# A change to a kernel

A Trainium2 kernel in raw Bass. Each change is traced through the code before it is run; then its result is given, and at the end why.

## The inputs

From the reference program:

~~~python
D_MODEL = 2048
BATCH = 1
SEQ = 256
DEPTH = 2
CTX_LEN = 256
GRID_W = 64
Q_BLOCK = 128
ROPE_THETA = 10000.0
EPS = 1e-6
GQA_HEADS = 8
GQA_KV_HEADS = 2
GQA_GROUP = GQA_HEADS // GQA_KV_HEADS
GQA_HEAD_DIM = 128
GQA_WIDTH = GQA_HEADS * GQA_HEAD_DIM
MLA_HEADS = 8
MLA_NOPE_DIM = 128
MLA_ROPE_DIM = 64
MLA_QK_DIM = MLA_NOPE_DIM + MLA_ROPE_DIM
MLA_V_DIM = 128
MLA_Q_RANK = 512
MLA_KV_RANK = 512
MLA_WIDTH = MLA_HEADS * MLA_V_DIM
D_MIX = GQA_WIDTH + MLA_WIDTH
IN_SIZES = (GQA_WIDTH, GQA_KV_HEADS * GQA_HEAD_DIM, GQA_KV_HEADS * GQA_HEAD_DIM, GQA_WIDTH,
            MLA_Q_RANK, MLA_KV_RANK, MLA_ROPE_DIM, MLA_WIDTH)
D_IN = GQA_WIDTH + 2 * GQA_KV_HEADS * GQA_HEAD_DIM + GQA_WIDTH + MLA_Q_RANK + MLA_KV_RANK + MLA_ROPE_DIM + MLA_WIDTH
D_POOL = D_MODEL // 2
D_ATTN = D_MODEL // 2
D_MIX_2 = D_POOL + D_ATTN
POOL_WINDOWS = (2, 4, 8, 16)
N_POOL_GROUPS = len(POOL_WINDOWS)
POOL_GROUP = D_POOL // N_POOL_GROUPS
DIFF_HEAD_DIM = 64
ROPE_BASE = 10000.0
def setup_inputs(seed=0):
    out = dict(first_inputs(seed))
    for name, value in second_inputs(seed + 1).items():
        if name != "x":
            out[name + "_2"] = value
    return out
def setup_inputs(seed=0):
    import zlib
    import numpy as np
    out = dict(_drawn_inputs(seed))
    spreads = {}
    factors = {'ctx': 3.554,
     'b_ada': 8.0,
     'norm_g': 8.0,
     'q_gain': 8.0,
     'k_gain': 8.0,
     'cq_gain': 8.0,
     'ckv_gain': 8.0,
     'w_uq': 3.374,
     'norm_w_2': 3.827,
     'pool_scale_2': 5.988,
     'q_norm_w_2': 8.0,
     'k_norm_w_2': 8.0,
     'lambda_q1_2': 3.451,
     'lambda_k1_2': 8.0,
     'lambda_k2_2': 7.483,
     'subln_w_2': 35.187}
    for name, (base, spread) in spreads.items():
        noise = np.random.default_rng([zlib.crc32(name.encode()), seed]).standard_normal(out[name].shape)
        drawn = base * np.exp(spread * noise) if base else spread * noise
        out[name] = __import__('jax').numpy.asarray(drawn.astype(out[name].dtype))
    for name, factor in factors.items():
        out[name] = (out[name] * factor).astype(out[name].dtype)
    return out
~~~

## The kernel

This version passes the check below. Parts that the changes do not touch are left out, as marked.

~~~python
# ... lines 1 to 4 stand in the diff
P = 128
D = 2048
KC = D // P
S = 256
T = 2 * S
HEADS = 8
HD = 128
KV_HEADS = 2
# ... lines 13 to 15 left out
LAYERS = 4
# ... lines 17 to 19 left out
PAD = 8
# ... lines 21 to 24 left out
GF = 256
ADA_UNIT = 2048
ADA_ROWS = 3 * D // P
ADA_BLOCKS = 3 * D // 512
ADA_FIRST = 8
ADA_QUADS = LAYERS * ADA_BLOCKS
ADA_RING = 6
OPEN_UNITS = 4 * (ADA_FIRST + 1)
ADA_SPANS = ((0, 2),) + tuple((layer, part) for layer in range(1, LAYERS) for part in range(3))
# ... lines 34 to 39 left out
BY_QUARTER = tuple((j, s) for s in range(4) for j in range(2))
PAIRED = ((0, 0), (1, 0), (0, 1), (1, 1), (0, 2), (0, 3), (1, 2), (1, 3))
IN_TURN = tuple((j, s) for j in range(2) for s in range(4))
LAT = slice(S, T)
# ... lines 44 to 49 stand in the diff
                        "knorm", "att", "qk", "sub", "perm", "step", "xsq"), 0)
    def add(kind, **kw):
# ... lines 52 to 60 stand in the diff
        at["ada"] += ada
        at["sq"] += sum(1 for h in range(2 * pairs) if squares(name, h))
        if evac in ("copy", "res"):
            at["fd"] += 2 * pairs
        else:
            at["fa"] += 2 * pairs
            at["tfull"] += 2 * pairs
        if evac == "res":
            at["xsq"] += 2 * pairs - 1
        if sub:
            at["sub"] += HEADS
    def attention(layer, comps, scale, slots, both, wide=False):
# ... lines 73 to 82 left out
    def all_stages(groups):
        return {4 * g + s: (kind, j, s) for g, (kind, j) in groups.items() for s in range(4)}
# ... lines 85 to 88 left out
    at["ada"] += ADA_FIRST
    for layer in range(LAYERS):
        both = layer % 2 == 0
        toks = ALL if both else LAT
        if layer > 0:
            add("root", layer=layer)
# ... lines 95 to 113 stand in the diff
                at["root"] += 1
                at["apply"] += RC
            count_ranks()
            for name, groups, t, turn in (("cq", [("QN", g, "feat") for g in range(4)]
                                           + [("QR", g, "feat") for g in range(2)], toks, ()),
                                          ("ckv", [("KN", g, "feat") for g in range(4)]
                                           + [("VM", g, "tok") for g in range(4)], ALL,
                                           (("KR", 0), ("QR", 0), ("QR", 1), ("QR", 2), ("QR", 3)))):
                add("short", name=name, layer=layer, toks=t, evac=groups, turn=turn,
                    ranks="ckv" if name == "cq" else None)
                at["slot"] += len(groups)
                at["group"] += len(groups)
                at["fd"] += len(groups)
                at["perm"] += len(turn)
                if name == "cq":
# ... lines 129 to 150 stand in the diff
    phases[-1]["end"] = dict(at)
    return phases
def squares(name, group):
    return name in ("q", "k") or (name == "kv" and group == 0)
def build(nc, dram, out):
    PH = plan_phases()
    SLOTS = PH[-1]["end"]["slot"]
    ctx = ExitStack()
    with ctx:
        cursor = [(nc.sbuf_base + 31) // 32 * 32]
        def place(name, shape, dt=F32, at=None):
# ... lines 162 to 184 left out
        Q = place("mix_a", [P, HEADS, T])
        G = place("mix_b", [P, HEADS, T])
# ... lines 187 to 190 left out
        ada_w = place("ada_w", [P, 2, ADA_UNIT])
# ... lines 192 to 205 left out
        pool_v = place("pool_values", [P, 2, PAD + S + PAD])
# ... lines 207 to 220 left out
        B = ctx.enter_context(nc.psum_tensor("turned", [P, 512], F32))
        AD = ctx.enter_context(nc.psum_tensor("modulation", [P, 512], F32))
        def sem(name):
            return ctx.enter_context(nc.semaphore(name))
        raw_landed = [sem(f"raw_landed{i}") for i in range(RAW)]
        ada_landed = [sem(f"ada_landed{i}") for i in range(ADA_RING)]
        high_done, low_done = sem("high_done"), sem("low_done")
        slot_used = sem("slot_used")
# ... lines 229 to 231 left out
        ada_used, ada_rowed = sem("ada_used"), sem("ada_rowed")
        ada_col, ada_ready = sem("ada_col"), sem("ada_ready")
# ... lines 234 to 245 left out
        tr_done, pt_done, o_done, o_read = sem("tr_done"), sem("pt_done"), sem("o_done"), sem("o_read")
        sub_sq, sub_sum, sub_root, sub_normed = sem("sub_sq"), sem("sub_sum"), sem("sub_root"), sem("sub_normed")
        y_high, y_low = sem("y_high"), sem("y_low")
# ... lines 249 to 252 left out
        ends = {e: sem(f"phase_end_{e}") for e in ("pe", "act", "dve")}
        own_act, own_dve, own_pool = sem("own_act"), sem("own_dve"), sem("own_pool")
        block = ctx.enter_context(nc.Block())
# ... lines 256 to 263 stand in the diff
            if pi > 0 and (ph["kind"] in HANDED or ph.get("sync")):
                for s in ends.values():
                    eng.wait_ge(s, pi)
        def rounds(ph, body):
            for i in range(ph["pairs"]):
                body(i)
        def columns_ready(layer, parts):
            return ADA_FIRST if layer == 0 and parts == 2 else \
                ADA_FIRST + ADA_SPANS.index((layer, parts - 1)) + 1
        def span_of(quad):
            return (quad - ADA_FIRST) // 4, (quad - ADA_FIRST) % 4
        FREE = []
        na = nd = 2
        for ph in PH:
# ... lines 278 to 288 left out
        for ph in PH:
# ... lines 290 to 299 left out
        for ph in PH:
# ... lines 301 to 306 left out
        for e, layer in enumerate(sorted(v[0] for v in SWAPS.values())):
            SWAP_DMAS.append(SWAP_DMAS[-1] + (2 if layer < 2 else 8))
        PARTS, n_parts = [], 0
        for ph in PH:
# ... lines 311 to 328 left out
        swapped = pool_s[:, :, 0:S]
        def opens(ph, i):
# ... lines 331 to 343 stand in the diff
                split(PH[pi + 1]["at"]["slot"] + beside[t])
        def slot_plan(ph, i):
            if opens(ph, i):
                return BY_QUARTER
            return PAIRED if ph["ahead"] and i == 0 else IN_TURN
# ... lines 349 to 363 left out
        def _(sp):
            ws, was = dram["w_slots"], dram["ada_slots"]
            def slot(n):
                if n >= RAW:
                    sp.wait_ge(slot_used, n - RAW + 1)
                sp.dma_start(raw[:, n % RAW, :], ws[n, :, :]).then_inc(raw_landed[n % RAW], 16)
                if n in SWAPS:
                    swap(*SWAPS[n])
            def swap(layer, kind, j, e):
                sp.wait_ge(freed_dve, GROUP_FREED[e])
                if kind == "k":
                    sp.wait_ge(k_normed, KNORMS[e] + 1)
                if e > 0:
                    sp.wait_ge(roped, e)
                buf = {"q": (Q, G), "k": (kb, k2)}[kind][layer // 2]
                half = 64 if layer < 2 else 16
                for p in range(0, P, half):
                    sp.dma_start(swapped[p:p + half, :, :], buf[p ^ half:(p ^ half) + half, 2 * j:2 * j + 2, LAT]
# ... lines 382 to 395 stand in the diff
                            sp.dma_start(consts.ap(), dram["consts"]).then_inc(const_in, 16)
                            sp.dma_start(xT[:, :, :], dram["x0"]).then_inc(x_in, 16)
                            for c in range(4):
                                for half in range(2):
                                    for u in range(8 * c + 4 * half, 8 * c + 4 * half + 4):
                                        unit(u)
# ... lines 402 to 406 left out
                            for u in range(4 * ADA_FIRST, OPEN_UNITS):
                                unit(u)
# ... lines 409 to 420 stand in the diff
                        slot(at["slot"] + k)
        @block.gpsimd
        def _(pool):
# ... lines 424 to 430 left out
            for ph in PH:
# ... lines 432 to 435 left out
                for n_tile, t in enumerate((6, 7, 4, 5, 2, 3, 0, 1)):
# ... lines 437 to 439 left out
                    pool.wait_ge(freed_dve, 2 + ph["at"]["fd"] + n_tile // 2 + 1)
                    own()
                    step(nc.gpsimd.tensor_copy(pool_v[:, seg, PAD:PAD + S], v))
                    src, dst, width = pool_v, pool_s, 1
                    while width < w:
# ... lines 445 to 448 left out
                        src, dst, width = dst, src, 2 * width
# ... lines 450 to 456 left out
                    nc.gpsimd.tensor_tensor(v, dst[:, seg, 0:S], v, ALU.subtract).then_inc(pooled, 1)
                    pool.wait_ge(pooled, 8 * (ph["layer"] - 2) + n_tile + 1)
# ... lines 459 to 461 left out
        def _(act):
            own_n = [0]
            def high(n):
# ... lines 465 to 467 left out
                if n >= SPL:
                    act.wait_ge(slot_used, n - SPL + 1)
                nc.scalar.copy(whi[:, n % SPL, :], raw[:, n % RAW, :]).then_inc(high_done, 1)
            def row_copy(b, units):
                if b > 0:
                    act.wait_ge(ada_col, b)
                act.wait_ge(ada_used, units)
                nc.scalar.copy(ada_row, (quad_bank(b) if b < ADA_FIRST else AD)[:, :]).then_inc(ada_rowed, 1)
# ... lines 476 to 478 left out
            def take_squares(complete, half, n, count):
                act.wait_ge(slot_used, complete)
                if count > 0:
                    act.wait_ge(sums_done, count)
                    if KNORMS[count]:
                        act.wait_ge(k_normed, KNORMS[count])
                nc.scalar.activation(tmp[:, 0:2, 0:n], M[:, 2 * half:2 * half + 2, 0:n],
                                     ACT.Square).then_inc(squared, 1)
            def rank_side(ph, k):
# ... lines 488 to 490 left out
                toks, raw_c, high_c, _, sq, root, mean, sums = rank_places(ph)
                w = toks.stop - toks.start
                if k == 0:
                    act.wait_ge(t_free, 1 + at["tfull"])
                    act.wait_ge(ada_col, ADA_FIRST + span_of(at["ada"])[0])
# ... lines 496 to 502 left out
                if k == 3:
                    for t in range(RC):
                        act.wait_ge(scaled, at["apply"] + t + 1)
                        nc.scalar.copy(high_c[:, t, :], raw_c[:, t, :]).then_inc(part_high, 1)
# ... lines 507 to 589 left out
            def sub_side(ph, k):
# ... lines 591 to 594 left out
                if k % 2:
                    act.wait_ge(sub_sum, ph["at"]["sub"] + t + 1)
                    mean_and_root(tmp[:, 3, 0:w], tmp[:, 2, 0:w], SC[:, 0, 0:w], 1.0 / HD).then_inc(sub_root, 1)
                    return
                if t == 0:
                    act.wait_ge(o_read, ph["at"]["att"])
                if ph["at"]["sub"] + t > 0:
                    act.wait_ge(sub_normed, ph["at"]["sub"] + t)
                nc.scalar.activation(tmp[:, 2, 0:w], G[:, t, toks], ACT.Square).then_inc(sub_sq, 1)
# ... lines 604 to 609 left out
            for pi, ph in enumerate(PH):
                at, kind = ph["at"], ph["kind"]
                handed_over(pi, act)
                if kind == "start":
# ... lines 614 to 617 left out
                    for c in range(2):
                        nc.scalar.copy(stat[:, 7, c:c + 1], sc32[:, c, 0:1]).then_inc(freed_act, 1)
                elif kind == "root":
                    x_root(ph["layer"])
                elif kind == "apply" and ph["name"] == "ada":
                    layer = ph["layer"]
                    act.wait_ge(ada_ready, columns_ready(layer, 2))
# ... lines 625 to 627 left out
                    if layer == 2:
                        act.wait_ge(x_final, KC)
                        act.dma_start(dram["x_scratch"], xT[:, :, LAT]).then_inc(x_out, 16)
                elif kind == "linear":
                    n0, par0 = at["slot"], at["group"] % 2
                    n = ph["toks"].stop - ph["toks"].start
                    def evac(i, j):
# ... lines 635 to 638 left out
                        if ph["evac"] == "res" and ph["layer"] == 1:
# ... lines 640 to 642 left out
                            for t in range(2):
# ... lines 644 to 647 left out
                                    act.wait_ge(x_tile, 2 * ph["layer"] + t + 1)
# ... lines 649 to 651 left out
                                dst = gained[:, t, :] if g == 0 else tmp[:, 4, t * S:(t + 1) * S]
# ... lines 653 to 656 left out
                            act.wait_ge(x_tile, 2 * ph["layer"] + 1)
# ... lines 658 to 661 left out
                        act.wait_ge(slot_used, n0 + 8 * i + 4 * (j + 1))
# ... lines 663 to 665 left out
                    def round_(i):
# ... lines 667 to 669 left out
                        for k in range(8):
                            if 8 * i + k >= ph["ahead"]:
                                high(n0 + 8 * i + k + 1)
                            if k == evac_slot(ph, i):
                                evac(i, 0)
                            head_side(ph, 8 * i + k)
# ... lines 676 to 685 stand in the diff
                    for k in range(len(ph["evac"]) if kind == "short" else 2):
                        high(at["slot"] + k + 1)
                        att_side(ph, at["slot"] + k)
                        rank_side(ph, k)
                elif kind == "attn":
                    a = ph["att"]
# ... lines 692 to 697 left out
                elif kind == "ysplit":
# ... lines 699 to 706 left out
                    for t in range(2 * HEADS):
                        src = (Q if t < HEADS else G)[:, t % HEADS, ph["toks"]]
                        nc.scalar.copy(hh[:, t, ph["toks"]], src).then_inc(y_high, 1)
# ... lines 710 to 719 left out
            act.wait_ge(x_out, 16 * LAYERS)
        @block.vector
        def _(dve):
# ... lines 723 to 734 left out
            def ada_columns(b):
                dve.wait_ge(ada_col, b + 1)
                src = quad_bank(b)[:, 0:16].rearrange("p (m c) -> p m c", m=4)
                dst = adaT[:, :, :].rearrange("p (b m) c -> p b m c", m=4)
# ... lines 739 to 742 left out
                last.then_inc(ada_ready, 1)
            def span_columns(span):
                dve.wait_ge(ada_col, ADA_FIRST + span + 1)
                layer, part = ADA_SPANS[span]
                r = layer * ADA_ROWS + part * KC
                src = AD[:, 0:64].rearrange("p (m b c) -> p b m c", m=4, b=4)
                dst = adaT[:, r:r + KC, :].rearrange("p (b m) c -> p b m c", m=4)
                bias = adaB[:, r:r + KC].rearrange("p (b m) -> p b m", m=4)
                for c in range(4):
                    last = nc.vector.tensor_tensor(dst[:, :, :, c], src[:, :, :, c], bias, ALU.add)
                last.then_inc(ada_ready, 1)
# ... lines 754 to 764 left out
            def rank_side(ph, k):
# ... lines 766 to 768 left out
                toks, raw_c, high_c, low_c, _, root, mean, _ = rank_places(ph)
# ... lines 770 to 923 left out
            def att_weights(a, s, ring, t0):
# ... lines 925 to 934 left out
                else:
# ... lines 936 to 939 left out
                    nc.vector.scalar_tensor_tensor(p0, tmp[:, t0 + (c0 + 1) % ring, 0:nk], r1, p0,
                                                   ALU.mult, ALU.add).then_inc(p_done, 1)
            def att_output(a, s, o):
                h, q0, _ = a["steps"][s]
                dve.wait_ge(o_done, a["at0"] + s + 1)
                if a["wide"]:
                    g = G[:, h, q0:q0 + P]
                    nc.vector.tensor_tensor(g, o, g, ALU.mult).then_inc(o_read, 1)
                else:
                    dst = (Q if a["comps"] == 1 else G)[:, h, q0:q0 + P]
                    nc.vector.tensor_copy(dst, o).then_inc(o_read, 1)
# ... lines 951 to 962 left out
            def sub_side(ph, k):
# ... lines 964 to 967 left out
                dve.wait_ge(sub_root, ph["at"]["sub"] + t + 1)
# ... lines 969 to 974 left out
            for pi, ph in enumerate(PH):
# ... lines 976 to 983 left out
                elif kind == "root":
                    layer = ph["layer"]
                    dve.wait_ge(ada_ready, columns_ready(layer, 2))
# ... lines 987 to 1009 left out
                elif kind == "linear":
                    n0, par0, toks = at["slot"], at["group"] % 2, ph["toks"]
                    n = toks.stop - toks.start
# ... lines 1013 to 1019 stand in the diff
                        half = (par0 + j) % 2
                        ps = M[:, 2 * half:2 * half + 2, :]
                        g = i * 2 + j
                        complete = n0 + 8 * i + group_end(ph, i, j)
                        if ph["evac"] == "copy":
                            if squares(ph["name"], g):
                                dve.wait_ge(squared, at["sq"] + g + 1)
                            else:
                                dve.wait_ge(slot_used, complete)
                            gain = None
                            if ph["mode"] == "tok" or (ph["mode"] == "kv" and j == 1):
                                v, gv = (v2, g) if ph["mode"] == "tok" else (vb, 0)
                                dst = v[:, :, :].rearrange("p t (g f) -> p t g f", f=GF)[:, :, gv, :]
                                ps = ps.rearrange("p b (h f) -> p (b h) f", f=GF)
                            else:
                                buf = {"Q": Q, "G": G, "KV": kb, "K2": k2, "C": craw}[ph["dst"]]
                                dst = buf[:, :, :].rearrange("p (g t) n -> p g t n", t=2)[:, 3 - g if ph["name"] == "pool_v" else g + ph["off"], :, toks]
                                ps = ps[:, :, 0:n]
                                gain = {"q": ("q_gain", "q_norm"), "kv": ("k_gain",) * 2,
                                        "k": ("k_norm",) * 2}.get(ph["name"])
                            if gain:
                                c = COL[gain[layer // 2]] + layer % 2
                                gain = cols[:, c:c + 1]
                            nc.vector.tensor_scalar(dst, ps, gain if gain is not None else 1.0, None,
# ... lines 1044 to 1049 stand in the diff
                            for t in range(2):
                                for st in ((0, 1) if n == T else (1,)):
                                    c = 2 * (layer // 2) + st
# ... lines 1053 to 1063 left out
                            if layer < LAYERS - 1 and g < 2 * ph["pairs"] - 1:
# ... lines 1065 to 1071 left out
                                else:
                                    done.then_inc(x_squared, 1)
                                    dve.wait_ge(x_squared, 6 * layer + g)
                                    nc.vector.tensor_tensor(tmp[:, 2:4, :], tmp[:, 2:4, :], sq,
                                                            ALU.add).then_inc(x_summed, 1)
                            if layer == 1 and g < 2 * ph["pairs"] - 1:
                                dve.wait_ge(x_gained, 2 * g + 2)
                                if g > 0:
                                    if g > 1:
                                        dve.wait_ge(x_gain_sum, g - 1)
                                    nc.vector.tensor_tensor(gained, gained,
                                                            tmp[:, 4, :].rearrange("p (t n) -> p t n", t=2),
                                                            ALU.add).then_inc(x_gain_sum, 1)
                        else:
                            dve.wait_ge(freed_act, 2 + at["fa"] + g + 1)
                            if ph["sub"]:
                                dve.wait_ge(sub_normed, at["sub"] + 2 * g + 2)
                            dst = (Q if ph["dst"] == "Q" else G)[:, :, :].rearrange(
                                "p (g t) n -> p g t n", t=2)[:, g, :, toks]
                            tp = tmp[:, 0:2, 0:n]
                            if ph["evac"] == "silu":
                                nc.vector.tensor_scalar(dst, tp, 1.0, None, ALU.mult).then_inc(t_free, 1)
                            else:
                                nc.vector.tensor_tensor(dst, dst, tp, ALU.mult).then_inc(t_free, 1)
                    def round_(i):
# ... lines 1097 to 1099 left out
                        for k in range(8):
                            if 8 * i + k >= ph["ahead"]:
                                low(n0 + 8 * i + k + 1)
                            if k == evac_slot(ph, i):
                                evac(i, 0)
                            head_side(ph, 8 * i + k)
# ... lines 1106 to 1113 stand in the diff
                    toks, layer = ph["toks"], ph["layer"]
                    n = toks.stop - toks.start
                    for k, (name, g, mode) in enumerate(ph["evac"]):
                        low(at["slot"] + k + 1)
                        rank_side(ph, k)
                        if 1 <= k <= len(ph["turn"]):
                            turn, j = ph["turn"][k - 1]
# ... lines 1121 to 1124 left out
                            rotate(x, B[:, None, 0:S], tmp[:, 2:3, 0:S], ropeB, 1).then_inc(turned, 1)
                        half = (at["group"] + k) % 2
                        ps = M[:, 2 * half:2 * half + 2, :]
                        dve.wait_ge(slot_used, at["slot"] + k + 1)
                        if mode == "tok":
                            dst = vm[:, :, g * GF:(g + 1) * GF]
                            ps = ps.rearrange("p b (h f) -> p (b h) f", f=GF)
                        else:
                            buf = {"QN": qn, "QR": qr, "KN": kn}[name]
                            dst, ps = buf[:, 2 * g:2 * g + 2, toks], ps[:, :, 0:n]
                        nc.vector.tensor_copy(dst, ps).then_inc(freed_dve, 1)
                elif kind == "kr":
# ... lines 1137 to 1140 left out
                    dve.wait_ge(slot_used, at["slot"] + 2)
                    nc.vector.tensor_copy(krb[:, 0, :], M[:, 2 * half, :]).then_inc(freed_dve, 1)
                elif kind == "mix":
                    toks = ALL if ph["layer"] % 2 == 0 else LAT
                    n = toks.stop - toks.start
                    for k in range(2):
                        low(at["slot"] + k + 1)
                        for e in range(2):
# ... lines 1149 to 1152 left out
                            for t in range(2):
                                c = COL["pool_scale"] + 8 * (ph["layer"] - 2) + 2 * pg + t
                                last = nc.vector.tensor_scalar(Q[:, 2 * pg + t, toks], M[:, 2 * half + t, 0:n],
                                                               cols[:, c:c + 1], None, ALU.mult)
                            last.then_inc(freed_dve, 1)
# ... lines 1158 to 1164 stand in the diff
                            att_max(a, s + 1, 4)
                            att_weights(a, s, 4, 0)
                            att_weights(a, s + 1, 4, 0)
# ... lines 1168 to 1170 left out
                elif kind == "ysplit":
                    for t in range(2 * HEADS):
                        src = (Q if t < HEADS else G)[:, t % HEADS, ph["toks"]]
                        dve.wait_ge(y_high, 2 * HEADS * ph["layer"] + t + 1)
                        nc.vector.tensor_tensor(hl[:, t, ph["toks"]], src, hh[:, t, ph["toks"]].bitcast(F32),
                                                ALU.subtract).then_inc(y_low, 1)
# ... lines 1177 to 1180 left out
        def _(pe):
# ... lines 1182 to 1186 left out
            def rank_side(ph, k):
                if not ph.get("ranks") or k != 0:
                    return
                toks, _, _, _, sq, _, _, sums = rank_places(ph)
# ... lines 1191 to 1231 left out
            def ada_unit(u):
                q = u % 4
                place, landed, count = unit_place(u)
                pe.wait_ge(landed, 16 * count)
                if q == 0 and u >= 8:
                    pe.wait_ge(ada_ready, u // 4 - 1)
# ... lines 1238 to 1241 left out
                ins.then_inc(ada_used, 1)
# ... lines 1243 to 1250 left out
            def span_unit(u):
                span, part = span_of(u // 4)
                k = 4 * part + u % 4
                place, landed, count = unit_place(u)
                pe.wait_ge(landed, 16 * count)
                if k == 0:
                    pe.wait_ge(ada_ready, ADA_FIRST + span)
                for j in range(4):
                    ins = nc.tensor.matmul(AD[32 * j:32 * j + 32, :], sc32[:, k, :],
                                           place[:, j * 512:(j + 1) * 512], start=k == 0, stop=k == KC - 1)
                ins.then_inc(ada_used, 1)
            def span_cols(span):
                pe.wait_ge(ada_rowed, ADA_FIRST + span + 1)
                conds = IDENT.rearrange("p (j r) -> p j r", j=4)[:, :, 0:4]
                for m in range(4):
                    ins = nc.tensor.matmul(AD[:, 16 * m:16 * m + 16], ada_row[:, m * P:(m + 1) * P], conds,
                                           start=True, stop=True)
                ins.then_inc(ada_col, 1)
# ... lines 1269 to 1329 left out
            def att_values(a, s, pt, o):
                h, _, nk = a["steps"][s]
# ... lines 1332 to 1337 left out
            def att_side(ph, slot, pos):
# ... lines 1339 to 1342 left out
                if pos == 1 and s >= 1:
                    if s >= 2:
                        pe.wait_ge(o_read, a["at0"] + s - 1)
# ... lines 1346 to 1354 left out
            def sub_side(ph, k):
                if not ph["sub"] or k % 2:
                    return
                t, w = k // 2, ph["toks"].stop - ph["toks"].start
                pe.wait_ge(sub_sq, ph["at"]["sub"] + t + 1)
# ... lines 1360 to 1370 stand in the diff
                        j, s = BY_QUARTER[k]
                        if kk == 0:
# ... lines 1373 to 1379 left out
                        if kk == KS - 1:
                            ins.then_inc(slot_used, 1)
                    def opening():
                        for u in range(8):
                            ada_unit(u)
                            if u == 3:
                                pe.wait_ge(x_added, KC - 1)
# ... lines 1387 to 1406 left out
                        for u in range(4 * ADA_FIRST, OPEN_UNITS):
                            span_unit(u)
                    def round_(i):
# ... lines 1410 to 1416 stand in the diff
                                free_half(g0 + 2 * i + j)
                            n = n0 + 8 * i + k
                            pe.wait_ge(low_done, n + 1)
                            for kk in range(KS):
                                c = KS * s + kk
                                first, last = c == 0, c == KC - 1
                                if slot_plan(ph, i) is PAIRED and j == 0:
                                    if ph["name"] == "out":
                                        pe.wait_ge(y_low, KC * ph["layer"] + c + 1)
                                    else:
                                        pe.wait_ge(part_low, PARTS[pi - 1] + c + 1)
# ... lines 1428 to 1432 left out
                                if kk == KS - 1:
                                    ins.then_inc(slot_used, 1)
                                att_side(ph, n, kk)
# ... lines 1436 to 1450 stand in the diff
                        if layer == 1:
                            pe.wait_ge(x_gain_sum, g - 1)
# ... lines 1453 to 1456 left out
                        if layer == 1:
                            pe.wait_ge(x_gained, 2 * g + 2)
                            for t in range(2):
# ... lines 1460 to 1467 stand in the diff
                    rh, rl = rank_places(PH[pi - 1])[2:4]
                    for k, (_, _, mode) in enumerate(ph["evac"]):
                        n, half = at["slot"] + k, (at["group"] + k) % 2
                        free_half(at["group"] + k)
                        pe.wait_ge(low_done, n + 1)
                        for kk in range(KS):
                            if k == 0:
                                pe.wait_ge(part_low, PARTS[pi - 1] + kk + 1)
# ... lines 1476 to 1480 left out
                        ins.then_inc(slot_used, 1)
# ... lines 1482 to 1490 left out
                elif kind == "kr":
                    half = at["group"] % 2
                    free_half(at["group"])
                    for k in range(2):
                        n = at["slot"] + k
                        pe.wait_ge(low_done, n + 1)
                        for kk in range(8):
# ... lines 1498 to 1500 left out
                            if kk == 7:
                                ins.then_inc(slot_used, 1)
                            if kk % 2:
                                att_side(ph, n, kk // 2)
                elif kind == "mix":
                    toks = ALL if ph["layer"] % 2 == 0 else LAT
                    w = toks.stop - toks.start
                    for k in range(2):
# ... lines 1509 to 1512 left out
                        for e in range(2):
# ... lines 1514 to 1518 left out
                            for t in range(2):
                                for kk in range(2):
                                    ins = nc.tensor.matmul(M[:, 2 * half + t, 0:w], wr[:, e, kk, t * P:(t + 1) * P],
                                                           Q[:, 2 * pg + kk, toks], start=kk == 0, stop=kk == 1)
                            ins.then_inc(mix_done, 1)
                            if e == 1:
                                nc.tensor.drain().then_inc(slot_used, 1)
# ... lines 1526 to 1532 stand in the diff
                        t, v = s - 2, s - 3
                        if 0 <= t < len(a["steps"]):
                            if t >= 2:
                                pe.wait_ge(pt_done, a["at0"] + t - 1)
                            att_transpose(a, t, tmp[:, t % 4, :], SC[:, t % 2, :])
                        if v >= 0:
                            if v >= 2:
                                pe.wait_ge(o_read, a["at0"] + v - 1)
# ... lines 1541 to 1584 left out
    return dict(consts=consts, rope_gqa=rope(128, 64), rope_mla=rope(64, 32), rope_diff=rope(64, 16),
                pool_edge=np.ascontiguousarray(edge, f), select=sel)
# ... lines 1587 to 1595 left out
    for layer in range(2):
# ... lines 1597 to 1609 left out
    for layer in range(2):
# ... lines 1611 to 1625 left out
    ada = np.stack([i["w_ada"][0], i["w_ada"][1], i["w_ada_2"][0], i["w_ada_2"][1]])
# ... lines 1627 to 1629 left out
    ada = np.concatenate([first.reshape(-1, P, ADA_UNIT)] + spans)
# ... lines 1631 to 1658 left out
~~~

## The check

Each version is built for the chip and then run in the instruction-level simulator with its race detector on. The run must end, and the outputs must be finite and agree with the reference within bounds. A version can fail by a data race, a semaphore race, a deadlock, NaN or inf, wrong values, a read of memory that it has not written, or a refusal by the build. The simulator fills memory that was never written with NaN and refuses most reads of bytes that still belong to an earlier tile.

## Change 1, to the kernel above

~~~diff
--- before.py
+++ after.py
@@ -1,4 +1,5 @@
 from contextlib import ExitStack
+import itertools
 import numpy as np
 import concourse.bass as bass
 from concourse import mybir
@@ -44,6 +45,9 @@
 ALL = slice(0, T)
 def lam_init(layer):
     return 0.8 - 0.6 * float(np.exp(-0.3 * layer))
+ONE, SECOND = ((0, 1), (0, 5)), ((1, 1), (1, 5))
+FOUR = ((0, 0), (0, 2), (0, 4), (0, 6))
+ALONG = ONE + SECOND + ((2, 1), (2, 5), (3, 1))
 def plan_phases():
     phases = []
     at = dict.fromkeys(("slot", "group", "fd", "fa", "tfull", "ada", "sq", "ms", "root", "apply", "head", "kroot",
@@ -52,9 +56,13 @@
         ph = dict(kind=kind, at=dict(at), **kw)
         phases.append(ph)
         return ph
-    def linear(name, layer, pairs, toks, mode, evac, dst, ada=0, sync=False, heads=None, att=None, sub=None,
+    def linear(name, layer, pairs, toks, mode, evac, dst, twos=(), front=0, sync=False, heads=None, att=None, sub=None,
                ahead=0, off=0, ranks=None):
-        add("linear", name=name, layer=layer, pairs=pairs, toks=toks, mode=mode, evac=evac, dst=dst, ada=ada,
+        ada, u = (front + 2 * len(twos)) // 4, 4 * at["ada"]
+        units = {(i, k): (u + front + 2 * n, u + front + 2 * n + 1) for n, (i, k) in enumerate(twos)}
+        assert (front + 2 * len(twos)) % 4 == 0
+        add("linear", name=name, layer=layer, pairs=pairs, toks=toks, mode=mode, evac=evac, dst=dst,
+            units=units, front=tuple(range(u, u + front)),
             sync=sync, heads=heads or {}, att=att, sub=sub, ahead=ahead, off=off, ranks=ranks)
         at["slot"] += 8 * pairs
         at["group"] += 2 * pairs
@@ -95,19 +103,20 @@
             add("apply", layer=layer, name="ada")
             at["apply"] += KC
         q_heads = {7: ("q", 0, 0), 8: ("q", 1, 0), 9: ("q", 0, 1), 11: ("q", 1, 1), 12: ("q", 2, 0), 14: ("q", 2, 1)}
+        q_units = dict(twos=((0, 1), (0, 5)) + SECOND) if layer == 0 else dict(front=6, twos=ONE[:1])
         if layer < 2:
-            linear("q", layer, 2, toks, "feat", "copy", "Q", heads=q_heads, ahead=5, ada=2)
-            linear("kv", layer, 1, ALL, "kv", "copy", "KV", ada=1, heads=all_stages({0: ("q", 3), 1: ("k", 0)}))
+            linear("q", layer, 2, toks, "feat", "copy", "Q", heads=q_heads, ahead=5, **q_units)
+            linear("kv", layer, 1, ALL, "kv", "copy", "KV", twos=(ONE, FOUR)[layer], heads=all_stages({0: ("q", 3), 1: ("k", 0)}))
             att = attention(layer, 1, HD ** -0.5, 34, both)
             att["first"] = at["slot"]
-            linear("cq", layer, 1, toks, "feat", "copy", "C", att=att, ada=1)
-            linear("ckv", layer, 1, ALL, "feat", "copy", "C", att=att, off=2, ada=1)
-            linear("g_mla", layer, 2, toks, "feat", "silu", "G", att=att, ada=2)
+            linear("cq", layer, 1, toks, "feat", "copy", "C", att=att, twos=(FOUR, ())[layer])
+            linear("ckv", layer, 1, ALL, "feat", "copy", "C", att=att, off=2, twos=FOUR)
+            linear("g_mla", layer, 2, toks, "feat", "silu", "G", att=att, twos=(FOUR + SECOND, ONE + SECOND)[layer])
             add("kr", layer=layer, att=att)
             at["slot"] += 2
             at["group"] += 1
             at["fd"] += 1
-            linear("g_gqa", layer, 2, toks, "feat", "gate", "Q", sync=True, ranks="cq", ada=1)
+            linear("g_gqa", layer, 2, toks, "feat", "gate", "Q", sync=True, ranks="cq", twos=(ONE + SECOND, ())[layer])
             def count_ranks():
                 at["step"] += RC
                 at["ms"] += RC
@@ -129,22 +138,23 @@
                     count_ranks()
             add("attn", layer=layer, att=attention(layer, 1, (HD + 64) ** -0.5, 0, both, True), name="mla")
         else:
-            ada = 2 if layer == 2 else 0
-            linear("q", layer, 2, toks, "feat", "copy", "G", heads=q_heads, ahead=5, ada=ada)
-            linear("k", layer, 2, ALL, "feat", "copy", "K2", ada=ada,
+            both_rounds = ONE + SECOND if layer == 2 else ()
+            linear("q", layer, 2, toks, "feat", "copy", "G", heads=q_heads, ahead=5, **q_units)
+            linear("k", layer, 2, ALL, "feat", "copy", "K2", twos=both_rounds,
                    heads=all_stages({0: ("q", 3), 1: ("k", 0), 2: ("k", 1), 3: ("k", 2)}))
-            linear("v", layer, 2, ALL, "tok", "copy", "V2", ada=ada, heads=all_stages({0: ("k", 3)}))
+            linear("v", layer, 2, ALL, "tok", "copy", "V2", twos=both_rounds, heads=all_stages({0: ("k", 3)}))
             att = attention(layer, 2, 64 ** -0.5, 34, both)
             att["first"] = at["slot"]
-            linear("pool_v", layer, 2, toks, "feat", "copy", "Q", ada=ada, att=att)
+            linear("pool_v", layer, 2, toks, "feat", "copy", "Q", twos=both_rounds, att=att)
             add("mix", layer=layer, att=att)
             at["slot"] += 2
             at["group"] += 4
             at["fd"] += 4
-            linear("pool_g", layer, 2, toks, "feat", "gate", "Q", ada=ada, att=att)
-            linear("attn_g", layer, 2, toks, "feat", "gate", "G", ada=ada, sync=True, sub=True)
+            linear("pool_g", layer, 2, toks, "feat", "gate", "Q", att=att)
+            linear("attn_g", layer, 2, toks, "feat", "gate", "G", sync=True, sub=True)
         add("ysplit", layer=layer, toks=toks)
-        linear("out", layer, 4, toks, "feat", "res", "X", ada=4 if layer < LAYERS - 1 else 0, ahead=3)
+        linear("out", layer, 4, toks, "feat", "res", "X", front=2,
+               twos=ALONG if layer in (0, 2) else ONE[:1], ahead=3)
         if layer != 1:
             add("store", layer=layer)
     assert at["ada"] == ADA_QUADS, at["ada"]
@@ -256,8 +266,6 @@
         N_CONST = 16 * 4
         N_TABLES = 16 * 4
         X_IN = {0: 32, 1: 64, 2: 96, 3: 112}
-        ADA_AFTER = (1, 1, 5, 5)
-        ADA_COLUMN = 6
         HANDED = ("start", "attn", "ysplit")
         def handed_over(pi, eng):
             ph = PH[pi]
@@ -331,13 +339,30 @@
             return ph["at"]["slot"] == 0 and i == 0
         def quad_bank(b):
             return (AD, B)[b % 2]
+        UNIT_AT, last_in = [], {}
+        turn = itertools.count()
+        AWAY = {u: r for ph in PH if ph["kind"] == "linear" and len(ph["front"]) == 6
+                for r, u in enumerate(ph["front"][2:])}
+        times = [0] * ADA_RING
+        for u in range(4 * ADA_QUADS):
+            r = u % ADA_RING if u < OPEN_UNITS else AWAY[u] if u in AWAY else 4 + next(turn) % 2
+            times[r] += 1
+            UNIT_AT.append((r, times[r], last_in.get(r)))
+            last_in[r] = u
         def unit_place(u):
-            if u < OPEN_UNITS:
-                r = u % ADA_RING
-                place = ada_w[:, r - 4, :] if r >= 4 else \
-                    (Q, G)[r // 2][:, 4 * (r % 2):4 * (r % 2) + 4, :].rearrange("p t n -> p (t n)")
-                return place, ada_landed[r], u // ADA_RING + 1
-            return ada_w[:, u % 2, :], ada_landed[4 + u % 2], OPEN_UNITS // ADA_RING + (u - OPEN_UNITS) // 2 + 1
+            r, count, _ = UNIT_AT[u]
+            place = ada_w[:, r - 4, :] if r >= 4 else \
+                (Q, G)[r // 2][:, 4 * (r % 2):4 * (r % 2) + 4, :].rearrange("p t n -> p (t n)")
+            return place, ada_landed[r], count
+        AHEAD = {(2, 3): 2, (2, 7): 3, (3, 2): 4, (3, 4): 5, (3, 6): 0, (3, 7): 1}
+        def front_of(layer):
+            return next(ph["front"] for ph in PH if ph["kind"] == "linear" and ph["name"] == "q" and
+                        ph["layer"] == layer)
+        def ends_span(u):
+            return u >= OPEN_UNITS and u % 4 == 3 and span_of(u // 4)[1] == 3
+        def columns_at(ph, i, k):
+            us = ph["units"].get((i, k), ())
+            return [span_of(u // 4)[0] for u in us if ends_span(u)]
         def split_beside(pi, t, split):
             beside = {5: {3: 1, 5: 2, 7: 3, 10: 4, 13: 5}, 3: {3: 1, 7: 2, 11: 3}}[PH[pi + 1]["ahead"]]
             if t in beside:
@@ -382,14 +407,16 @@
                                  ).then_inc(perm_done, 16)
             def unit(u):
                 place, landed, _ = unit_place(u)
-                used = u + 1 - (ADA_RING if u < OPEN_UNITS else 2)
-                if used > 0:
-                    sp.wait_ge(ada_used, used)
+                if UNIT_AT[u][2] is not None:
+                    sp.wait_ge(ada_used, UNIT_AT[u][2] + 1)
+                if u in AWAY:
+                    layer = next(ph["layer"] for ph in PH if ph["kind"] == "linear" and u in ph["front"])
+                    sp.wait_ge(y_low, KC * layer)
                 sp.dma_start(place, was[u, :, :]).then_inc(landed, 16)
             for ph in PH:
                 at = ph["at"]
                 if ph["kind"] == "linear":
-                    n0, u0 = at["slot"], 4 * at["ada"]
+                    n0 = at["slot"]
                     def round_(i):
                         if opens(ph, i):
                             sp.dma_start(sc_in[:, :, :], dram["cond"]).then_inc(cond_in, 16)
@@ -409,12 +436,15 @@
                             return
                         for k in range(8):
                             slot(n0 + 8 * i + k)
-                            if ph["name"] == "out" and ph["layer"] < 2 and i == 0 and k == 0:
-                                sp.wait_ge(slot_used, n0)
-                            if i < ph["ada"] and k in ADA_AFTER:
-                                for q in range(4):
-                                    if ADA_AFTER[q] == k:
-                                        unit(u0 + 4 * i + q)
+                            if ph["name"] == "out" and (i, k) == (0, 0):
+                                if ph["layer"] < 2:
+                                    sp.wait_ge(slot_used, n0)
+                                for u in ph["front"]:
+                                    unit(u)
+                            for u in ph["units"].get((i, k), ()):
+                                unit(u)
+                            if ph["name"] == "out" and ph["layer"] < LAYERS - 1 and (i, k) in AHEAD:
+                                unit(front_of(ph["layer"] + 1)[AHEAD[(i, k)]])
                     rounds(ph, round_)
                 elif ph["kind"] in ("short", "kr", "mix"):
                     for k in range(len(ph["evac"]) if ph["kind"] == "short" else 2):
@@ -676,10 +706,8 @@
                             att_side(ph, n0 + 8 * i + k)
                             sub_side(ph, 8 * i + k)
                             rank_side(ph, 8 * i + k)
-                            if k == ADA_COLUMN and i < ph["ada"]:
-                                span, part = span_of(at["ada"] + i)
-                                if part == 3:
-                                    row_copy(ADA_FIRST + span, 4 * (at["ada"] + i) + 4)
+                            for span in columns_at(ph, i, k - 1):
+                                row_copy(ADA_FIRST + span, 4 * (ADA_FIRST + 4 * span) + 16)
                         evac(i, 1)
                     rounds(ph, round_)
                 elif kind in ("short", "kr", "mix"):
@@ -1013,7 +1041,6 @@
                     layer = ph["layer"]
                     if ph["evac"] == "res":
                         dve.wait_ge(x_in, X_IN[layer])
-                        dve.wait_ge(ada_ready, columns_ready(layer, 3))
                     if ph["name"] in ("kv", "k") and layer > 0:
                         dve.wait_ge(x_out, 16 * layer)
                     def evac(i, j):
@@ -1044,6 +1071,8 @@
                                                     ALU.mult).then_inc(freed_dve, 1)
                         elif ph["evac"] == "res":
                             dve.wait_ge(slot_used, complete)
+                            if g == 0:
+                                dve.wait_ge(ada_ready, columns_ready(layer, 3))
                             xg = xT[:, :, :].rearrange("p (g t) n -> p g t n", t=2)
                             gate = adaT[:, :, :].rearrange("p (g t) c -> p g t c", t=2)
                             base = (layer * ADA_ROWS + 2 * KC) // 2
@@ -1106,8 +1135,10 @@
                             att_side(ph, n0 + 8 * i + k)
                             sub_side(ph, 8 * i + k)
                             rank_side(ph, 8 * i + k)
-                        if i < ph["ada"] and span_of(at["ada"] + i)[1] == 3:
-                            span_columns(span_of(at["ada"] + i)[0])
+                            for span in columns_at(ph, i, k - 2):
+                                span_columns(span)
+                        for span in columns_at(ph, i, 6):
+                            span_columns(span)
                         evac(i, 1)
                     rounds(ph, round_)
                 elif kind == "short":
@@ -1158,7 +1189,7 @@
                         att_side(ph, at["slot"] + k)
                 elif kind == "attn":
                     a = ph["att"]
-                    outs = (B, AD)
+                    outs = (AD, B)
                     for s in range(0, len(a["steps"]) + 4, 2):
                         if s < len(a["steps"]):
                             att_max(a, s, 4)
@@ -1360,11 +1391,16 @@
                 nc.tensor.matmul(SC[:, 0, 0:w], ONES, tmp[:, 2, 0:w], start=True, stop=True).then_inc(sub_sum, 1)
             for pi, ph in enumerate(PH):
                 at, kind = ph["at"], ph["kind"]
+                if kind == "ysplit":
+                    if ph["layer"] < 2:
+                        pe.wait_ge(o_read, at["att"] - 1)
+                    for u in PH[pi + 1]["front"]:
+                        span_unit(u)
                 handed_over(pi, pe)
                 if kind == "start":
                     pe.wait_ge(cond_ready, 1)
                 elif kind == "linear":
-                    n0, g0, u0, toks = at["slot"], at["group"], 4 * at["ada"], ph["toks"]
+                    n0, g0, toks = at["slot"], at["group"], ph["toks"]
                     w = toks.stop - toks.start
                     def opening_part(h):
                         k, kk = h // KS, h % KS
@@ -1410,7 +1446,6 @@
                         if opens(ph, i):
                             opening()
                             return
-                        beside = i < ph["ada"]
                         for k, (j, s) in enumerate(slot_plan(ph, i)):
                             half = (g0 + j) % 2
                             if s == 0:
@@ -1436,15 +1471,15 @@
                             head_side(ph, 8 * i + k)
                             sub_side(ph, 8 * i + k)
                             rank_side(ph, 8 * i + k)
-                            if beside and k in ADA_AFTER:
-                                for q in range(4):
-                                    if ADA_AFTER[q] == k:
-                                        span_unit(u0 + 4 * i + q)
-                            if beside and k == ADA_COLUMN and span_of(at["ada"] + i)[1] == 3:
-                                span_cols(span_of(at["ada"] + i)[0])
+                            for u in ph["units"].get((i, k), ()):
+                                span_unit(u)
+                            for span in columns_at(ph, i, k - 1):
+                                span_cols(span)
                     rounds(ph, round_)
                     if ph["evac"] == "res" and ph["layer"] < LAYERS - 1:
                         layer, g = ph["layer"], 2 * ph["pairs"] - 1
+                        for u in front_of(layer + 1)[0:2]:
+                            span_unit(u)
                         pe.wait_ge(x_summed, at["xsq"] + g)
                         token_sums(tmp[:, 2, :], 0, True)
                         token_sums(tmp[:, 3, :], 0, False)
@@ -1460,8 +1495,12 @@
                                 token_sums(tmp[:, 4, t * S:(t + 1) * S], 4, False)
                         pe.wait_ge(freed_dve, 2 + at["fd"] + g + 1)
                         token_sums(tmp[:, 1, :], 0, False).then_inc(x_sums, 1)
+                        for u in front_of(layer + 1)[2:4]:
+                            span_unit(u)
                 elif kind == "root":
                     x_broadcast(ph["layer"])
+                    for u in front_of(ph["layer"])[4:6]:
+                        span_unit(u)
                 elif kind == "short":
                     toks = ph["toks"]
                     w = toks.stop - toks.start
@@ -1526,7 +1565,7 @@
                             att_side(ph, n, (1, 3)[e])
                 elif kind == "attn":
                     a = ph["att"]
-                    outs = (B, AD)
+                    outs = (AD, B)
                     for s in range(len(a["steps"]) + 3):
                         if s % 2 == 0 and s < len(a["steps"]):
                             att_score_pair(a, s, 4)
~~~

### Trace

1. The hunks, in order.
- The import and tables add `itertools`, `ONE`, `SECOND`, `FOUR` and `ALONG`.
- `linear` replaces `ada` with `twos` and `front`, storing `units` and `front`.
- The plan redistributes the modulation units over the phases.
- `UNIT_AT` and `AWAY` place units in `ada_w`, Q and G, counted on `ada_landed[r]`. `AHEAD` fixes when SP loads six of them.
- SP's waits become the last user of the place, plus `y_low` for Q/G.
- ACT, DVE and PE issue row copies, columns and units at listed slots (bank AD; `ada_used`, `ada_rowed`, `ada_col`, `ada_ready`).
- DVE moves the gate-column wait to g == 0.
- PE issues units before `ysplit`'s handover, after `out`, and in `root`.
- `outs` becomes (AD, B) on both PE and DVE.

2. Is the unit total right? The start counts 8 quads.
- Layer 0: q 2, kv 1, cq 2, ckv 2, g_mla 3, g_gqa 2, out (2+14)/4=4, total 16.
- Layer 1: q (6+2)/4=2, kv 2, ckv 2, g_mla 2, out 1, total 9.
- Layer 2: 2+2+2+2+4=12. Layer 3: 2+1=3.
- 8+16+9+12+3=48=`ADA_QUADS`, and every `% 4` assertion holds.

3. Unit numbers.
- Layer 0: q0 32-39, kv0 40-43, cq0 44-51, ckv0 52-59, g_mla0 60-71, g_gqa0 72-79, out0 80-95.
- Layer 1: q1 96-103, kv1 104-111, ckv1 112-119, g_mla1 120-127, out1 128-131.
- Layer 2: q2 132-139, k2 140-147, v2 148-155, pool_v2 156-163, out2 164-179.
- Layer 3: q3 180-187, out3 188-191.
- The opening takes 32-35, which match q0's (0,1) and (0,5); round 1 takes 36-39.
- PE order is monotone: 80,81 before `ysplit`, 82-95 along out0, 96,97 then 98,99 after it, 100,101 in root, 102,103 at q1 (0,1). So `ada_used` >= u+1 does mean unit u is done.

4. Does each span end where its columns get issued? Ends are 47, 63, 79, ..., 191.
- 47 is at cq0 (0,2), 63 at g_mla0 (0,2), 79 at g_gqa0 (1,5), 95 at out0 (3,1).
- 111 is at kv1 (0,6), 127 at g_mla1 (1,5), 143 at k2 (0,5), 159 at pool_v2 (0,5).
- 175 is at out2 (2,1), 191 at out3 (0,1). None falls in a `front`.
- PE and ACT act at k+1, DVE at k+2. For (0,6), PE and ACT act at k=7 and DVE by `columns_at(ph, i, 6)` after the loop. Each span is therefore handled exactly once.
- `row_copy` waits `4 * (ADA_FIRST + 4 * span) + 16`: 48 for span 0, which is unit 47 done.

5. Are columns in time? Root 1 needs span 2 (g_gqa0), root 2 needs spans 4 and 5 (kv1, g_mla1), and root 3 needs spans 7 and 8 (pool_v2, out2). Gates of layers 0, 1 and 2 come from cq0, out0 and k2. Layer 3's gate, span 9, is read by `evac(0, 0)` of out3. With `PAIRED`, group 0 completes at k=5, and DVE issues `span_columns` at k=3. Had the old wait stayed at the phase start it would have blocked DVE; moving it to `if g == 0:` closes this.

6. Can a span's first unit deadlock? The tightest gap is cq0: 47 at (0,2), PE columns at k=3, unit 48 at (0,4) waiting `ada_ready` >= 9. DVE raises it at the end of its k=4. PE has already issued slot 4's matmuls and `att_side` positions before the unit. The printed DVE work there is `low(n0+5)`, evacuation and `att_side`; DVE's `att_side` body is left out, and nothing printed makes it need PE's slot 5. g_mla0 has the same gap. Elsewhere the next first unit comes later: out2 has 175 at (2,1) and 176 at (2,5).

7. Places. Non-away units alternate 4, 5 from u=36. 34 and 35 were the last in r=4 and r=5, so unit 36 waits `ada_used` >= 35. 94→4, 95→5, 96→4, 97→5, 98-101→0-3, 102→4. Each DMA waits for its place's last reader, which itself waited `16 * count` on that semaphore, so no two DMAs are in flight on one `ada_landed`. The Trainium skill warns that two DMAs sharing a semaphore can fill each other's count; this rules it out. SP loads 98 before 96, but they use different semaphores with counts fixed by u order per place.

8. Do the away units overwrite live Q or G? Unit 98 goes to Q[:, 0:4, :] at out0 (2,3), after `y_low` >= 16 (`KC * layer`, layer 1). In `ysplit`, DVE reads Q or G after `y_high`, so sixteen `y_low` cover both engines' reads; PE's earlier reads lie before the handovers. Out2 waits for 48, reached in its own ysplit. Out evacuates to xT. The next writer is q's evacuation, behind `slot_used` from PE, which has passed units 98-101; the Trainium skill's tensor page says matmuls complete in program order. Root and apply: the opening already kept units in Q and G beside layer 0's work. Buffers aliased by `place(..., at=)` are left out.

9. Can SP block PE before `ysplit`? At out0, SP loads slot n0, waits `slot_used` >= n0 (all earlier slots, attained before attention), then sends 80 and 81, which wait for 78 and 79. PE consumes them before `handed_over`. Units 82 and 83 at (0,1) wait `ada_used` 81 and 82, met by PE without ACT's or DVE's `ysplit`. Slots n0+1, n0+2 and n0+3 can then arrive for the splits beside `ysplit`. At q1 (0,1), unit 102 waits for 96, which PE issues right after out0's rounds. No cycle.

10. AD against attention. Do steps end on B? DVE takes steps in pairs, so the count is even and the last output uses the odd bank. With `outs = (AD, B)` that is B; AD's last reader is the one before it, closed by `pe.wait_ge(o_read, at["att"] - 1)`. Had `outs` stayed (B, AD), unit 80 would have collided in the bank. Both attention phases start with spans closed: units 80 and 128 are span starts. The lines that index `outs` are partly left out.

11. AD held open elsewhere. Root and its sums now run with a span open (96-99 before root 1), and layer 2's `mix` runs with 160-163 in AD. `mix` writes M. The banks of `token_sums` and `x_broadcast` are left out, so this stays open. AD as their target would lose sums; no printed line puts them there.

12. ACT's rank wait, `ADA_FIRST + span_of(at["ada"])[0]`: g_gqa0 has 18, giving 10, reached in g_mla0. Short cq has 20, giving 11, reached in g_gqa0. Layer 1 gives 14, reached in g_mla1. Rank scratch places are left out. All can be met.

13. Names: `ADA_AFTER`, `ADA_COLUMN` and `u0` have no printed user left. DVE's `turn` is assigned inside its own function and does not touch the counter.

14. Weighing: no printed line fails. The riskiest new access is PE's write to AD before the `ysplit` handover, closed by `o_read` >= att-1 with the swapped `outs`; next are the DMAs into Q and G, closed by `y_low`. The residue is the unseen bank of the root sums and unseen aliases. The forecast is a pass.

Verdict before the run: it passes the check (chance of passing: 80 in 100).

### Result

The version passed the check. It also gave the right result on a Trainium2 chip.

## Why change 1 passed

A near version deadlocked:

~~~text
DeadlockException: Deadlock detected!
simulate(): machine quiescent with 52 timeline(s) still parked — deadlock:
  core 0 I-16066: parked on SemWait { wait: SyncWait { sync_type: semaphore, id: 120, ant_name: Some("ada_ready"), wait_mode: sem_ge_imm, wait_value: Some(13), wait_reg: None }, receive_overhead_ns: 29 }
  core 0 I-1700: parked on SemWait { wait: SyncWait { sync_type: semaphore, id: 114, ant_name: Some("freed_dve"), wait_mode: sem_ge_imm, wait_value: Some(81), wait_reg: None }, receive_overhead_ns: 8 }
[cut]
~~~

From that version to this one:

~~~diff
--- before.py
+++ after.py
@@ -47,5 +47,5 @@
     return 0.8 - 0.6 * float(np.exp(-0.3 * layer))
 ONE, SECOND = ((0, 1), (0, 5)), ((1, 1), (1, 5))
-FOUR = ((0, 1), (0, 3), (0, 5), (0, 7))
+FOUR = ((0, 0), (0, 2), (0, 4), (0, 6))
 ALONG = ONE + SECOND + ((2, 1), (2, 5), (3, 1))
 def plan_phases():
@@ -1138,4 +1138,6 @@
                             for span in columns_at(ph, i, k - 2):
                                 span_columns(span)
+                        for span in columns_at(ph, i, 6):
+                            span_columns(span)
                         evac(i, 1)
                     rounds(ph, round_)
~~~

The plan most easily breaks where a span's last unit falls late in a one-round phase. `for k in range(8)` handles finished spans with `columns_at(ph, i, k - 1)` on PE and ACT and `columns_at(ph, i, k - 2)` on DVE. A span ending at k=7 is therefore handled by no engine, and one ending at k=6 is missed only by DVE.

In kv1 (units 104-111), unit 111 ends span 4. With the near version's `FOUR`, it sits at (0,7), so neither the column matmuls nor `span_columns(4)` is ever issued. `ada_ready` stops at 8+4=12. Span 5's first unit, 112 in ckv1 at (0,1), waits `pe.wait_ge(ada_ready, ADA_FIRST + span)` = 13. That is the printed `ada_ready` wait of 13; I-16066 is likely this wait. The `freed_dve` wait of 81 likely follows from it.

Here `FOUR` ends at (0,6): PE and ACT act at k=7, and DVE acts through the added `columns_at(ph, i, 6)` before `evac(i, 1)`. `FOUR` alone, without that DVE line, would leave `ada_ready` at 12 as well (not run). The rule comes from the code's loop bounds, and the message agrees with it. The version also passed on the chip.

The trace in hindsight. The forecast was right. Step 4 decided it: it lists every span end, places 111 at kv1 (0,6), and finds DVE's handling after the loop. Step 14 ranks the AD write as riskiest, though the near version broke on the column timing of step 4.



Steps 6, 8, 10, 11 and 12 leaned on left-out lines: DVE's `att_side`, aliases, the use of `outs`, the banks of the root sums, and rank scratch. In step 10 the even step count is inferred from DVE's pairing. The pass shows that none of these gave a fault in the simulated run, and the chip's result was right.

To carry over. When per-slot work is moved and its follow-up is issued one or two slots later inside the same loop, check on each engine that the follow-up of the last listed slot still falls within the loop or in a tail after it.
